# A change to a kernel

A Trainium2 kernel in Tile. Each change is traced through the code before it is run; then its result is given, and at the end why.

## The reference

~~~python
import numpy as np
def setup_inputs():
    m, k, n = 2048, 2048, 2048
    return {
        "a": np.random.randn(m, k).astype(np.float32),
        "b": np.random.randn(k, n).astype(np.float32),
        "gamma": np.random.randn(n).astype(np.float32),
        "eps": np.float32(1e-5),
    }
def reference(a: np.ndarray, b: np.ndarray, gamma: np.ndarray, eps: np.float32) -> np.ndarray:
    x = np.matmul(a, b)
    rms = np.sqrt(np.mean(x ** 2, axis=-1, keepdims=True) + eps)
    return (gamma * x / rms).astype(np.float32)
import numpy as _np_drawn
_drawn = setup_inputs
def setup_inputs():
    _np_drawn.random.seed(86419146)
    return _drawn()
~~~

## The kernel

This version passes the check below.

~~~python
from contextlib import ExitStack
import concourse.bass as bass
import concourse.tile as tile
from concourse import bass_utils, mybir
from concourse._compat import with_exitstack
from concourse.masks import make_identity
FP32 = mybir.dt.float32
BF16 = mybir.dt.bfloat16
FP16 = mybir.dt.float16
I32 = mybir.dt.int32
ACTF = mybir.ActivationFunctionType
ALU = mybir.AluOpType
@with_exitstack
def kernel_body(
    ctx: ExitStack,
    tc: tile.TileContext,
    a: bass.AP,
    b: bass.AP,
    gamma: bass.AP,
    eps: float,
    out: bass.AP,
):
    nc = tc.nc
    P = 128
    M, K = a.shape
    _, N = b.shape
    KT = K // P
    KP = KT // 2
    W2 = 2 * P
    MB = M // P
    CH = 512
    NCH = N // CH
    HALF = N // 2
    HB = 4
    NG = MB // 2
    G0 = HB // 2
    ctx.enter_context(tc.manual_schedule())
    consts = ctx.enter_context(tc.tile_pool(name="consts", bufs=1))
    a_pool = ctx.enter_context(tc.tile_pool(name="a_pool", bufs=2))
    sq_pool = ctx.enter_context(tc.tile_pool(name="sq_pool", bufs=1))
    stat_pool = ctx.enter_context(tc.tile_pool(name="stat_pool", bufs=4))
    msq_pool = ctx.enter_context(tc.tile_pool(name="msq_pool", bufs=8))
    ps_t = ctx.enter_context(tc.tile_pool(name="ps_t", bufs=1, space=bass.MemoryType.PSUM))
    ps_a = ctx.enter_context(tc.tile_pool(name="ps_a", bufs=7, space=bass.MemoryType.PSUM))
    inv_sqrt_n = 1.0 / float(N) ** 0.5
    early = consts.tile([P, 6 * 2048], BF16, name="early")
    head_at = consts.tile([P, KT, HB, P], BF16, name="head_at")
    raw = [[consts.tile([P, 2, HALF], BF16, name=f"b_{j}_{kp}") for kp in range(KP)]
           for j in range(2)]
    t_left = consts.tile([P, 3, KP, CH], BF16, name="t_left")
    t_right = early.rearrange("p (s k n) -> p s k n", s=3, k=KP)
    sums = [t_left, t_right]
    a0f = early[:, 0:2048].bitcast(FP32).rearrange("p (r k) -> p r k", r=HB)
    NAH = 6
    ah_slot = [early[:, 6144 + s * 1024:6144 + (s + 1) * 1024].rearrange("p (r k) -> p r k", r=HB)
               for s in range(NAH)]
    at_even = consts.tile([P, 2, KT, P], FP16, name="at_even")
    at_odd = (head_at.rearrange("p t r m -> p (t r m)").bitcast(FP16)
              [:, 0:2 * K].rearrange("p (b t m) -> p b t m", b=2, t=KT))
    x_slot = [consts.tile([P, HALF], FP32, name=f"x_{n}") for n in range(8)]
    spare = head_at.rearrange("p t r m -> p (t r m)")[:, K:2 * K].bitcast(FP32)
    spare = [spare[:, 0:CH], consts.tile([P, CH], FP32, name="t_first")]
    def a16_slot(mb):
        flat = head_at.rearrange("p t r m -> p (t r m)").bitcast(FP16)
        return flat[:, (2 + mb % 2) * K:(3 + mb % 2) * K]
    s_sum = {s: consts.tile([P, KP, P], FP16, name=f"s_{s}") for s in (1, 2, 5, 6, 7)}
    def at(mb):
        return (at_even, at_odd)[(mb // 2) % 2][:, mb % 2]
    for h, queue in enumerate((nc.sync, nc.scalar)):
        queue.dma_start(out=a0f[:, 2 * h:2 * h + 2, :],
                        in_=a[2 * h * P:(2 * h + 2) * P, 0:W2].rearrange("(r p) k -> p r k", p=P))
    def ah(kp):
        return ah_slot[(kp - 1) % NAH]
    def load_b(j, kp):
        for t in range(2):
            lo = kp * W2 + t * P
            nc.gpsimd.dma_start(out=raw[j][kp][:, t, :],
                                in_=b[lo:lo + P, j * HALF:(j + 1) * HALF])
    def load_head(kp):
        nc.gpsimd.dma_start(
            out=ah(kp),
            in_=a[0:HB * P, kp * W2:(kp + 1) * W2].rearrange("(r p) k -> p r k", p=P))
        load_b(0, kp)
    a32 = {}
    def load_half(mb, h):
        if h == 0:
            a32[mb] = a_pool.tile([P, K], FP32, name="a32")
        nc.gpsimd.dma_start(out=a32[mb][:, h * HALF:(h + 1) * HALF],
                            in_=a[mb * P:(mb + 1) * P, h * HALF:(h + 1) * HALF])
    def load_block(mb):
        a32[mb] = a_pool.tile([P, K], FP32, name="a32")
        nc.gpsimd.dma_start(out=a32[mb], in_=a[mb * P:(mb + 1) * P, :])
    pace = consts.tile([P, 1], FP32, name="pace")
    def wait_for(src):
        nc.gpsimd.tensor_copy(out=pace, in_=src)
    load_b(0, 0)
    identity_f = t_left[:, 2, KP - 1, 0:2 * P].bitcast(FP32)
    make_identity(nc, identity_f)
    load_head(1)
    for kp in range(2, 4):
        load_head(kp)
    warm = sq_pool.tile([P, 2 * CH], BF16, name="sq")
    nc.vector.memset(warm, 0.0)
    nc.vector.memset(pace, 1.0)
    nc.scalar.activation(out=pace, in_=pace, func=ACTF.Sqrt)
    identity = consts.tile([P, P], BF16, name="identity")
    nc.vector.tensor_copy(out=identity, in_=identity_f)
    identity_h = consts.tile([P, P], FP16, name="identity_h")
    nc.vector.tensor_copy(out=identity_h, in_=identity_f)
    warm_bank = ps_a.tile([P, CH], FP32, name="acc")
    for _ in range(8):
        nc.tensor.matmul(warm_bank, warm[:, 0:P], warm[:, 0:CH], start=True, stop=True)
    gamma_sb = consts.tile([P, N], FP32, name="gamma_sb")
    def transpose_first():
        bank = [ps_t.tile([P, CH], FP32, name="tbank"), ps_a.tile([P, CH], FP32, name="acc")]
        view = [b.rearrange("p (r m) -> p r m", r=HB) for b in bank]
        for t in range(2):
            for r in range(HB):
                nc.tensor.matmul(view[t][:, r, :], a0f[:, r, t * P:(t + 1) * P], identity_f,
                                 is_transpose=True, start=(r == 0), stop=(r == HB - 1))
        for t, copy in enumerate((nc.vector.tensor_copy, nc.scalar.copy)):
            for h in range(2):
                copy(out=head_at[:, t, 2 * h:2 * h + 2, :], in_=view[t][:, 2 * h:2 * h + 2, :])
    def transpose_head(kp):
        bank = ps_t.tile([P, CH], FP32, name="tbank")
        view = bank.bitcast(BF16).rearrange("p (t r m) -> p t r m", t=2, r=HB)
        for t in range(2):
            for r in range(HB):
                nc.tensor.matmul(
                    view[:, t, r, :], ah(kp)[:, r, t * P:(t + 1) * P], identity,
                    is_transpose=True,
                    start=(t == 0 and r == 0), stop=(t == 1 and r == HB - 1),
                )
        nc.vector.tensor_copy(out=head_at[:, 2 * kp:2 * kp + 2, :, :], in_=view)
    a16 = {}
    def transpose_half(mb, g, own_bank):
        if own_bank:
            bank = ps_t.tile([P, CH], FP32, name="tbank")
        else:
            bank = ps_a.tile([P, CH], FP32, name="acc")
        view = bank.bitcast(FP16).rearrange("p (g m) -> p g m", m=P)
        for n in range(8):
            kt = g * 8 + n
            nc.tensor.matmul(
                view[:, n, :], a16[mb][:, kt * P:(kt + 1) * P], identity_h,
                is_transpose=True, start=(n == 0), stop=(n == 7),
            )
        return view
    def take_transposed(mb, g, view, copy):
        copy(out=at(mb)[:, g * 8:(g + 1) * 8, :], in_=view)
    def transpose_dma(mb):
        nc.sync.dma_start_transpose(at(mb), a16[mb])
    msq = {}
    n_sq = {}
    def new_msq(mb):
        msq[mb] = msq_pool.tile([P, NCH + 1], FP32, name="msq")
        n_sq[mb] = 0
    for mb in range(HB):
        new_msq(mb)
        nc.gpsimd.memset(msq[mb][:, NCH - 1:NCH], 0.0)
        nc.gpsimd.memset(msq[mb][:, NCH:], float(eps))
    norm = {}
    factor = {}
    def row_norm(mb):
        n2 = stat_pool.tile([P, 2], FP32, name="n2")
        for h in range(2):
            junk = sq_pool.tile([P, 2 * CH], BF16, name="sq")
            nc.scalar.activation(out=junk, in_=a32[mb][:, h * HALF:(h + 1) * HALF],
                                 func=ACTF.Square, scale=2.0 ** -8, accum_out=n2[:, h:h + 1])
        norm[mb] = stat_pool.tile([P, 1], FP32, name="norm")
        nc.scalar.activation(out=norm[mb], in_=n2[:, 0:1], func=ACTF.Sqrt, bias=n2[:, 1:2],
                             scale=1.0)
    def row_factor(mb):
        s = stat_pool.tile([P, 1], FP32, name="s")
        nc.vector.tensor_scalar_max(out=s, in0=norm.pop(mb), scalar1=1e-18)
        nc.vector.reciprocal(out=s, in_=s)
        nc.vector.tensor_single_scalar(out=s.bitcast(I32), in_=s.bitcast(I32),
                                       scalar=0x7F800000, op=ALU.bitwise_and)
        new_msq(mb)
        nc.vector.tensor_scalar(out=msq[mb][:, NCH:], in0=s, scalar1=s, scalar2=float(eps),
                                op0=ALU.mult, op1=ALU.mult)
        factor[mb] = s
    def row_apply(mb):
        a16[mb] = a16_slot(mb)
        if mb < HB + 2:
            nc.vector.tensor_scalar_mul(out=a16[mb], in0=a32.pop(mb), scalar1=factor.pop(mb))
        else:
            nc.scalar.activation(out=a16[mb], in_=a32.pop(mb), func=ACTF.Copy,
                                 scale=factor.pop(mb))
    def quarter(g, r, c):
        if g < G0:
            return head_at[:, c::2, 2 * g + r, :]
        return at(2 * g + r)[:, c::2, :]
    def sum_of(g, s):
        return s_sum[s].bitcast(BF16) if g < G0 else s_sum[s]
    def a_sums(g, which, lo=0, hi=KP):
        a11, a12, a21, a22 = (quarter(g, r, c) for r in range(2) for c in range(2))
        terms = {1: (a11, a22, ALU.add), 2: (a21, a22, ALU.add), 5: (a11, a12, ALU.add),
                 6: (a21, a11, ALU.subtract), 7: (a12, a22, ALU.subtract)}
        for s in which:
            x, y, op = terms[s]
            nc.vector.tensor_tensor(out=sum_of(g, s)[:, lo:hi, :], in0=x[:, lo:hi, :],
                                    in1=y[:, lo:hi, :], op=op)
    def b_quarter(j, kp, r, c):
        return raw[j][kp][:, r, c * CH:(c + 1) * CH]
    def b_sums(j, kp):
        b11, b12, b21, b22 = (b_quarter(j, kp, r, c) for r in range(2) for c in range(2))
        for n, (x, y, op) in enumerate(((b11, b22, ALU.add), (b12, b22, ALU.subtract),
                                        (b21, b11, ALU.subtract))):
            nc.vector.tensor_tensor(out=sums[j][:, n, kp, :], in0=x, in1=y, op=op)
    def b_sums_in_place(j, kp):
        flat = raw[j][kp].rearrange("p t n -> p (t n)").rearrange("p (q n) -> p q n", q=4)
        nc.vector.tensor_tensor(out=flat[:, 1:3, :], in0=flat[:, 1:3, :], in1=flat[:, 0::3, :],
                                op=ALU.add)
    def product_matmul(g, j, m, bank, kp, start=True):
        lhsT = {3: quarter(g, 0, 0), 4: quarter(g, 1, 1)}[m] if m in (3, 4) else sum_of(g, m)
        rhs = {1: lambda: sums[j][:, 0, kp, :], 2: lambda: b_quarter(j, kp, 0, 0),
               3: lambda: sums[j][:, 1, kp, :], 4: lambda: sums[j][:, 2, kp, :],
               5: lambda: b_quarter(j, kp, 1, 1), 6: lambda: b_quarter(j, kp, 0, 1),
               7: lambda: b_quarter(j, kp, 1, 0)}[m]()
        nc.tensor.matmul(bank, lhsT[:, kp, :], rhs,
                         start=(start and kp == 0), stop=(kp == KP - 1),
                         skip_group_check=not start)
    def product(g, j, m, bank, start=True, within={}):
        for kp in range(KP):
            for work in within.get(kp, ()):
                work()
            product_matmul(g, j, m, bank, kp, start)
    x_half = {}
    n_x = [0]
    def square(mb, src):
        c = n_sq[mb]
        n_sq[mb] += 1
        sq = sq_pool.tile([P, 2 * CH], BF16, name="sq")
        nc.scalar.activation(out=sq[:, 0:CH], in_=src, func=ACTF.Square,
                             scale=inv_sqrt_n, accum_out=msq[mb][:, c:c + 1])
    def square_half(mb, h):
        c = n_sq[mb]
        n_sq[mb] += 1
        sq = sq_pool.tile([P, 2 * CH], BF16, name="sq")
        nc.scalar.activation(out=sq, in_=x_tile(mb, h), func=ACTF.Square,
                             scale=inv_sqrt_n, accum_out=msq[mb][:, c:c + 1])
    def x_tile(mb, h):
        if (mb, h) not in x_half:
            n = n_x[0]
            n_x[0] += 1
            if n < 8:
                slot = n
            else:
                g = n // 4
                slot = ((0, 4, 1, 5), (0, 1, 4, 5))[g // 2 % 2 == 0][n % 4] + 2 * (g % 2)
            x_half[mb, h] = x_slot[slot]
        return x_half[mb, h]
    def x_chunk(mb, c):
        return x_tile(mb, c // 2)[:, (c % 2) * CH:(c % 2 + 1) * CH]
    rms_of = {}
    def take_rms(mb):
        tot = stat_pool.tile([P, 1], FP32, name="tot")
        nc.vector.reduce_sum(out=tot, in_=msq.pop(mb), axis=mybir.AxisListType.X)
        rms_of[mb] = stat_pool.tile([P, 1], FP32, name="rms")
        nc.scalar.activation(out=rms_of[mb], in_=tot, func=ACTF.Sqrt)
    def inverse(rms):
        r = stat_pool.tile([P, 1], FP32, name="r")
        nc.vector.reciprocal(out=r, in_=rms)
        return r
    def inverse_rms(last, partial):
        rms = stat_pool.tile([P, 1], FP32, name="rms")
        nc.scalar.activation(out=rms, in_=last, func=ACTF.Sqrt, bias=partial, scale=1.0)
        return inverse(rms)
    def rows(mb, lo, hi):
        return out[mb * P:(mb + 1) * P, lo:hi]
    inverse_of = {}
    def scale(mb, order=(0, 1)):
        if mb not in inverse_of:
            if mb not in rms_of:
                take_rms(mb)
            inverse_of[mb] = inverse(rms_of.pop(mb))
        for h in order:
            x = x_half[mb, h]
            nc.vector.scalar_tensor_tensor(
                out=x, in0=x, scalar=inverse_of[mb], in1=gamma_sb[:, h * HALF:(h + 1) * HALF],
                op0=ALU.mult, op1=ALU.mult)
    def store(mb, order=(0, 1)):
        for h in order:
            nc.sync.dma_start(out=rows(mb, h * HALF, (h + 1) * HALF), in_=x_half.pop((mb, h)))
    def finish(mb, order=(0, 1)):
        for h in order:
            scale(mb, (h,))
            store(mb, (h,))
    def head_rhs(c, kt):
        return raw[c // 2][kt // 2][:, kt % 2, (c % 2) * CH:(c % 2 + 1) * CH]
    def head_matmul(bank, r, c, kt):
        nc.tensor.matmul(bank, head_at[:, kt, r, :], head_rhs(c, kt),
                         start=(kt == 0), stop=(kt == KT - 1))
    def new_bank():
        return ps_a.tile([P, CH], FP32, name="acc")
    later = [("b", kp) for kp in range(KP)] + [("a", n) for n in range(4)]
    def load_later(n):
        for _ in range(min(n, len(later))):
            kind, which = later.pop(0)
            load_b(1, which) if kind == "b" else load_half(HB + which // 2, which % 2)
    def stream(groups, kp, before=(), when=None):
        order = [(g, kt) for kt in (2 * kp, 2 * kp + 1) for g in groups]
        if kp == KP - 1 or (kp == 0 and not before):
            order.sort(key=lambda x: groups.index(x[0]))
        for n, (g, kt) in enumerate(order):
            if n == (when or len(groups)):
                for work in before:
                    work()
            if kt == 0:
                banks[g] = new_bank()
            head_matmul(banks[g], *g, kt)
    def stream_in_parts(g, kp):
        part = ps_t.tile([P, CH], FP32, name="tbank")
        for t in range(2):
            nc.tensor.matmul(part, head_at[:, 2 * kp + t, g[0], :], head_rhs(g[1], 2 * kp + t),
                             start=(t == 0), stop=(t == 1))
        x = x_chunk(*g)
        if kp == 0:
            nc.scalar.copy(out=x, in_=part)
        else:
            nc.vector.tensor_tensor(out=x, in0=part, in1=x, op=ALU.add)
    def evict(groups, on_vector):
        for n, g in enumerate(groups):
            copy = nc.vector.tensor_copy if n in on_vector else nc.scalar.copy
            copy(out=x_chunk(*g), in_=banks[g])
    PAIR = G0 - 1
    groups1 = [(r, c) for r in range(HB) for c in range(2)][:-1]
    last1 = (HB - 1, 1)
    banks = {}
    for r in range(HB):
        x_tile(r, 0)
    early_sums = {4: ((2,), 0, 6), 5: ((5,), 0, 7), 6: ((1,), 0, KP)}
    transpose_first()
    for kp in range(KP):
        if kp + 4 < KP:
            load_head(kp + 4)
        else:
            load_later(1)
        before = [lambda: transpose_head(kp + 1)] if kp + 1 < KP else []
        if kp in early_sums:
            before.append(lambda: a_sums(PAIR, *early_sums[kp]))
        stream(groups1, kp, before, len(groups1) + 5 if kp == 0 else None)
        if kp == KP - 1:
            evict(groups1, (1, 3, 5))
        stream_in_parts(last1, kp)
        if kp > 0:
            b_sums(0, kp - 1)
        if 0 < kp < KP - 2:
            b_sums_in_place(0, kp - 1)
    load_later(2)
    squares = groups1 + [last1]
    plain = [(r, c) for r in range(2) for c in (2, 3)]
    pair = {}
    def pair_matmul(m, kp):
        if kp == 0:
            pair[m] = new_bank()
        product_matmul(PAIR, 1, m, pair[m], kp)
    def stream_right(kp):
        def plain_matmuls(order):
            for g, kt in order:
                if kt == 0:
                    banks[g] = new_bank()
                head_matmul(banks[g], *g, kt)
        first, second = ([(g, 2 * kp + t) for g in plain] for t in range(2))
        if kp == 0:
            plain_matmuls(x for both in zip(first, second) for x in both)
            pair_matmul(2, kp)
            pair_matmul(5, kp)
            return
        if kp == KP - 1:
            pair_matmul(1, kp - 1)
        plain_matmuls(first)
        pair_matmul(2, kp)
        plain_matmuls(second)
        pair_matmul(5, kp)
        pair_matmul(1, kp if kp == KP - 1 else kp - 1)
    for kp in range(KP):
        load_later(1)
        b_sums(1, kp)
        stream_right(kp)
        square(squares[kp][0], x_chunk(*squares[kp]))
        if kp > 0:
            b_sums_in_place(1, kp - 1)
        if kp == 0:
            b_sums(0, KP - 1)
            b_sums_in_place(0, KP - 3)
        if kp == 1:
            b_sums_in_place(0, KP - 2)
            b_sums_in_place(0, KP - 1)
        if kp == 2:
            a_sums(PAIR, (2,), 6, KP)
            a_sums(PAIR, (5,), 7, KP)
        if kp in (3, 4):
            a_sums(PAIR, ((7, 6)[kp - 3],))
    nc.gpsimd.dma_start(out=gamma_sb, in_=gamma.partition_broadcast(P))
    load_block(HB + 2)
    load_block(HB + 3)
    r2, r3 = HB - 2, HB - 1
    for r in range(HB):
        x_tile(r, 1)
    x11, x12, x21, x22 = (x_chunk(r, c) for r in (r2, r3) for c in (2, 3))
    nc.scalar.copy(out=x22, in_=pair[2])
    nc.vector.tensor_tensor(out=x22, in0=pair[5], in1=x22, op=ALU.add)
    evict(plain, (2, 3))
    b_sums_in_place(1, KP - 1)
    product(PAIR, 1, 4, pair[2], start=False)
    row_norm(HB)
    row_norm(HB + 1)
    nc.vector.tensor_tensor(out=x22, in0=pair[1], in1=x22, op=ALU.subtract)
    row_factor(HB)
    product(PAIR, 1, 3, pair[5], start=False)
    row_apply(HB)
    nc.scalar.copy(out=x21, in_=pair[2])
    row_factor(HB + 1)
    row_apply(HB + 1)
    p7 = new_bank()
    turned = {}
    def turn(mb, g):
        turned[mb, g] = transpose_half(mb, g, g == 0)
    product(PAIR, 1, 7, p7, within={5: [lambda: turn(HB, 0)]})
    turn(HB, 1)
    for g in range(2):
        take_transposed(HB, g, turned[HB, g], nc.scalar.copy)
    nc.scalar.copy(out=x12, in_=pair[5])
    p6 = new_bank()
    product(PAIR, 1, 6, p6)
    a_sums(G0, (5,))
    for g in range(2):
        turn(HB + 1, g)
        take_transposed(HB + 1, g, turned[HB + 1, g], nc.vector.tensor_copy)
    square_half(0, 1)
    square_half(1, 1)
    take_rms(0)
    a_sums(G0, (2, 1))
    def pair_sums():
        nc.vector.tensor_tensor(out=x11, in0=x22, in1=x21, op=ALU.add)
        nc.vector.tensor_tensor(out=x22, in0=x22, in1=x12, op=ALU.add)
    def pair_ends():
        nc.vector.tensor_tensor(out=x11, in0=p7, in1=x11, op=ALU.add)
        nc.vector.tensor_tensor(out=x22, in0=p6, in1=x22, op=ALU.add)
    late = []
    def last_squares():
        while late:
            square(*late.pop(0))
    def group_half(g, j, hooks):
        ra, rb = 2 * g, 2 * g + 1
        c1, c2 = 2 * j, 2 * j + 1
        def at_hook(n):
            for work in hooks.get(n, ()):
                work()
        x11, x12, x21, x22 = (x_chunk(ra, c1), x_chunk(ra, c2), x_chunk(rb, c1), x_chunk(rb, c2))
        first = (g, j) == (G0, 0)
        c, t = spare if first else (x22, x22)
        at_hook(0)
        p2, p5 = new_bank(), new_bank()
        one, two = ((5, p5), (2, p2)) if first else ((2, p2), (5, p5))
        product(g, j, *one)
        nc.scalar.copy(out=c, in_=one[1])
        last_squares()
        at_hook(1)
        product(g, j, *two)
        nc.vector.tensor_tensor(out=t, in0=two[1], in1=c, op=ALU.add)
        at_hook(2)
        p1 = new_bank()
        product(g, j, 1, p1)
        nc.vector.tensor_tensor(out=t, in0=p1, in1=t, op=ALU.subtract)
        at_hook(3)
        product(g, j, 4, p2, start=False)
        nc.scalar.copy(out=x21, in_=p2)
        square(rb, x21)
        nc.vector.tensor_tensor(out=x11, in0=t, in1=x21, op=ALU.add)
        at_hook(4)
        product(g, j, 3, p5, start=False)
        nc.scalar.copy(out=x12, in_=p5)
        square(ra, x12)
        nc.vector.tensor_tensor(out=t, in0=t, in1=x12, op=ALU.add)
        at_hook(5)
        p7 = new_bank()
        product(g, j, 7, p7)
        nc.vector.tensor_tensor(out=x11, in0=p7, in1=x11, op=ALU.add)
        late.append((ra, x11))
        at_hook(6)
        p6 = new_bank()
        product(g, j, 6, p6)
        nc.vector.tensor_tensor(out=x22, in0=p6, in1=t, op=ALU.add)
        late.append((rb, x22))
        at_hook(7)
    def load_after(g, mb):
        wait_for(at(2 * g + 3)[:, KT - 1, 0:1] if g == G0 else x_chunk(2 * g + 1, 1)[:, 0:1])
        load_block(mb)
    def hooks_of(g, j):
        hooks = {n: [] for n in range(8)}
        nxt = 2 * g + 2
        def hook(n, work, *args):
            hooks[n].append(lambda: work(*args))
        def apply(mb):
            row_apply(mb)
            transpose_dma(mb)
        more = g + 1 < NG
        if j == 0:
            if g == G0:
                hook(0, finish, 0, (1,))
                hook(1, row_norm, nxt)
                hook(1, take_rms, 1)
                hook(2, row_factor, nxt)
                hook(2, finish, 0, (0,))
                hook(2, apply, nxt)
                hook(2, row_norm, nxt + 1)
                hook(2, a_sums, g, (7, 6))
                hook(2, finish, 1, (1, 0))
                hook(2, row_factor, nxt + 1)
                hook(2, pair_sums)
                hook(2, pair_ends)
                hook(4, apply, nxt + 1)
                hook(7, square_half, r2, 1)
            else:
                done = [2 * g - 2, 2 * g - 1]
                if g == G0 + 1:
                    done.insert(0, r3)
                else:
                    hook(1, row_norm, nxt)
                for mb in done:
                    hook(1, take_rms, mb)
                hook(2, row_factor, nxt)
                hook(2, apply, nxt)
                if g == G0 + 1:
                    hook(2, finish, r3)
                hook(2, row_norm, nxt + 1)
                hook(3, scale, 2 * g - 2)
                hook(3, row_factor, nxt + 1)
                hook(4, apply, nxt + 1)
                hook(4, store, 2 * g - 2)
        else:
            if g == G0:
                hook(1, take_rms, r2)
                hook(1, square_half, r3, 1)
                hook(2, finish, r2, (1, 0))
            else:
                hook(2, finish, 2 * g - 1)
            if more:
                hook(3, a_sums, g + 1, (2, 5, 1))
                hook(6, a_sums, g + 1, (7,))
                hook(7, a_sums, g + 1, (6,))
            if g + 2 < NG:
                hook(0, load_after, g, nxt + 2)
                if g == G0:
                    hook(2, wait_for, x_slot[HB + r2][:, 0:1])
                    hook(2, load_block, nxt + 3)
                    hook(5, row_norm, nxt + 2)
                else:
                    hook(0, load_block, nxt + 3)
        return hooks
    def last_group():
        g = NG - 1
        ra, rb = 2 * g, 2 * g + 1
        x11, x12, x21, x22 = ([x_chunk(mb, 2 * j + c) for j in range(2)]
                              for mb in (ra, rb) for c in range(2))
        xa, xb = x_tile(ra, 0), x_tile(rb, 0)
        gam = [gamma_sb[:, c * CH:(c + 1) * CH] for c in range(NCH)]
        gam_left = gamma_sb[:, 0:HALF]
        t = x22
        def partial(mb):
            m = msq[mb]
            part = stat_pool.tile([P, 1], FP32, name="part")
            nc.vector.tensor_scalar(out=part, in0=m[:, 0:1], scalar1=m[:, 1:2],
                                    scalar2=m[:, NCH:], op0=ALU.add, op1=ALU.add)
            return part
        def plus(part, mb, c):
            both = stat_pool.tile([P, 1], FP32, name="both")
            nc.vector.tensor_tensor(out=both, in0=part, in1=msq[mb][:, c:c + 1], op=ALU.add)
            return both
        def add(out, in0, in1, op=ALU.add):
            nc.vector.tensor_tensor(out=out, in0=in0, in1=in1, op=op)
        def scaled_gamma(x, src, r, gamma_of_x):
            nc.vector.scalar_tensor_tensor(out=x, in0=src, scalar=r, in1=gamma_of_x,
                                           op0=ALU.mult, op1=ALU.mult)
        def by_r(x, r):
            nc.scalar.activation(out=x, in_=x, func=ACTF.Copy, scale=r)
        p4 = []
        for j in range(2):
            p5, p1 = new_bank(), new_bank()
            p4.append(new_bank())
            product(g, j, 5, p5)
            nc.scalar.copy(out=t[j], in_=p5)
            last_squares()
            product(g, j, 1, p1)
            add(t[j], p1, t[j], ALU.subtract)
            if j == 0:
                finish(2 * g - 2)
            product(g, j, 4, p4[j])
            nc.scalar.copy(out=x21[j], in_=p4[j])
            add(x11[j], t[j], x21[j])
            if j == 0:
                finish(2 * g - 1)
            product(g, j, 3, p5, start=False)
            nc.scalar.copy(out=x12[j], in_=p5)
            square(ra, x12[j])
            add(t[j], x11[j], x12[j])
            p7 = new_bank()
            product(g, j, 7, p7)
            add(x11[j], p7, x11[j])
            square(ra, x11[j])
            if j == 0:
                product(g, j, 2, p4[j], start=False)
                nc.scalar.copy(out=x21[j], in_=p4[j])
                square(rb, x21[j])
                add(t[j], t[j], x21[j], ALU.subtract)
                pre_a = partial(ra)
                add(xa, xa, gam_left, ALU.mult)
                add(x21[j], x21[j], gam[0], ALU.mult)
        r_a = inverse_rms(msq[ra][:, NCH - 1:NCH], plus(pre_a, ra, 2))
        by_r(xa, r_a)
        nc.sync.dma_start(out=rows(ra, 0, HALF), in_=xa)
        p6 = new_bank()
        product(g, 0, 6, p6)
        add(x22[0], p6, t[0])
        square(rb, x22[0])
        nc.gpsimd.tensor_tensor(out=x22[0], in0=x22[0], in1=gam[1], op=ALU.mult)
        scaled_gamma(x_tile(ra, 1), x_tile(ra, 1), r_a, gamma_sb[:, HALF:])
        nc.sync.dma_start(out=rows(ra, HALF, N), in_=x_tile(ra, 1))
        product(g, 1, 2, p4[1], start=False)
        add(t[1], t[1], p4[1], ALU.subtract)
        square(rb, p4[1])
        pre_b = partial(rb)
        right = a_pool.tile([P, K], FP32, name="a32")[:, 0:HALF]
        half_sq = stat_pool.tile([P, 2], FP32, name="n2")
        halves = [slice(0, CH // 2), slice(CH // 2, CH)]
        p6 = [new_bank()[:, 0:CH // 2] for _ in halves]
        for bank, col in zip(p6, halves):
            for kp in range(KP):
                nc.tensor.matmul(bank, s_sum[6][:, kp, :], b_quarter(1, kp, 0, 1)[:, col],
                                 start=(kp == 0), stop=(kp == KP - 1))
        for h, col in enumerate(halves):
            add(x22[1][:, col], p6[h], t[1][:, col])
            nc.gpsimd.tensor_tensor(out=right[:, CH:][:, col], in0=x22[1][:, col],
                                    in1=gam[3][:, col], op=ALU.mult)
            sq = sq_pool.tile([P, 2 * CH], BF16, name="sq")
            nc.scalar.activation(out=sq[:, 0:CH // 2], in_=x22[1][:, col], func=ACTF.Square,
                                 scale=inv_sqrt_n, accum_out=half_sq[:, h:h + 1])
        part = stat_pool.tile([P, 1], FP32, name="part")
        nc.vector.tensor_scalar(out=part, in0=half_sq[:, 0:1], scalar1=pre_b,
                                scalar2=msq[rb][:, 2:3], op0=ALU.add, op1=ALU.add)
        add(right[:, 0:CH], p4[1], gam[2], ALU.mult)
        r_b = inverse_rms(half_sq[:, 1:2], part)
        by_r(right[:, 0:CH], r_b)
        nc.vector.tensor_scalar_mul(out=xb[:, 0:CH], in0=xb[:, 0:CH], scalar1=r_b)
        nc.sync.dma_start(out=rows(rb, 0, CH), in_=xb[:, 0:CH])
        nc.vector.tensor_scalar_mul(out=right[:, CH:], in0=right[:, CH:], scalar1=r_b)
        nc.sync.dma_start(out=rows(rb, HALF, N), in_=right)
        nc.vector.tensor_scalar_mul(out=xb[:, CH:], in0=xb[:, CH:], scalar1=r_b)
        nc.scalar.dma_start(out=rows(rb, CH, HALF), in_=xb[:, CH:])
    for g in range(G0, NG - 1):
        for j in range(2):
            group_half(g, j, hooks_of(g, j))
    last_group()
_INS = ['a', 'b', 'gamma', 'eps']
_OUTS = [((2048, 2048), 'float32')]
_NUMBERS = {'eps': 9.999999747378752e-06}
def kernel(**inputs):
    import numpy as _np
    import concourse.bacc as _bacc
    import concourse.tile as _tile
    from concourse import mybir as _mybir
    from concourse.bass_utils import run_bass_kernel_spmd as _run
    nc = _bacc.Bacc("TRN2", target_bir_lowering=False, num_devices=1)
    arrays, args = {}, []
    for name in _INS:
        if name in _NUMBERS:
            args.append(_NUMBERS[name])
            continue
        a = _np.ascontiguousarray(inputs[name])
        if a.dtype.kind in "iu":
            a = a.astype(_np.int64)
        arrays[f"in_{name}_dram"] = a
        args.append(nc.dram_tensor(f"in_{name}_dram", a.shape, _mybir.dt.from_np(a.dtype), kind="ExternalInput").ap())
    for i, (shape, dtype) in enumerate(_OUTS):
        dt = _mybir.dt.from_np(_np.dtype(dtype))
        args.append(nc.dram_tensor(f"out_{i}_dram", shape, dt, kind="ExternalOutput").ap())
    with _tile.TileContext(nc) as tc:
        kernel_body(tc, *args)
    r = _run(nc, [arrays], core_ids=[0])
    got = tuple(r.results[0][f"out_{i}_dram"] for i in range(len(_OUTS)))
    return got[0]
~~~

## The check

Each version is built for the chip and then run in the instruction-level simulator with its race detector on. The run must end, and the outputs must be finite and agree with the reference within bounds. A version can fail by a data race, a semaphore race, a deadlock, NaN or inf, wrong values, a read of memory that it has not written, or a refusal by the build. The simulator fills memory that was never written with NaN and refuses most reads of bytes that still belong to an earlier tile. Tile gives a tile its slot at its first write; tiles of one tag take their slots in the order in which the code first writes them, while other ready work may be reordered; a deadlock over slots is found when the kernel is built.

## Change 1, to the kernel above

~~~diff
--- before.py
+++ after.py
@@ -61,6 +61,8 @@
     spare = head_at.rearrange("p t r m -> p (t r m)")[:, K:2 * K].bitcast(FP32)
     spare = [spare[:, 0:CH], consts.tile([P, CH], FP32, name="t_first")]
     def a16_slot(mb):
+        if mb == HB:
+            return gamma_sb[:, 0:HALF].bitcast(FP16)
         flat = head_at.rearrange("p t r m -> p (t r m)").bitcast(FP16)
         return flat[:, (2 + mb % 2) * K:(3 + mb % 2) * K]
     s_sum = {s: consts.tile([P, KP, P], FP16, name=f"s_{s}") for s in (1, 2, 5, 6, 7)}
@@ -340,7 +342,7 @@
         before = [lambda: transpose_head(kp + 1)] if kp + 1 < KP else []
         if kp in early_sums:
             before.append(lambda: a_sums(PAIR, *early_sums[kp]))
-        stream(groups1, kp, before, len(groups1) + 5 if kp == 0 else None)
+        stream(groups1, kp, before, len(groups1) + (5 if kp == 0 else 3))
         if kp == KP - 1:
             evict(groups1, (1, 3, 5))
         stream_in_parts(last1, kp)
@@ -393,39 +395,45 @@
             a_sums(PAIR, (5,), 7, KP)
         if kp in (3, 4):
             a_sums(PAIR, ((7, 6)[kp - 3],))
-    nc.gpsimd.dma_start(out=gamma_sb, in_=gamma.partition_broadcast(P))
+    def load_gamma(j):
+        half = slice(j * HALF, (j + 1) * HALF)
+        nc.gpsimd.dma_start(out=gamma_sb[:, half], in_=gamma[half].partition_broadcast(P))
+    load_gamma(1)
     load_block(HB + 2)
-    load_block(HB + 3)
     r2, r3 = HB - 2, HB - 1
     for r in range(HB):
         x_tile(r, 1)
     x11, x12, x21, x22 = (x_chunk(r, c) for r in (r2, r3) for c in (2, 3))
     nc.scalar.copy(out=x22, in_=pair[2])
     nc.vector.tensor_tensor(out=x22, in0=pair[5], in1=x22, op=ALU.add)
-    evict(plain, (2, 3))
+    evict(plain[:2], (0, 1))
+    row_norm(HB)
+    row_norm(HB + 1)
+    evict(plain[2:3], ())
+    row_factor(HB)
+    row_apply(HB)
     b_sums_in_place(1, KP - 1)
     product(PAIR, 1, 4, pair[2], start=False)
-    row_norm(HB)
-    row_norm(HB + 1)
-    nc.vector.tensor_tensor(out=x22, in0=pair[1], in1=x22, op=ALU.subtract)
-    row_factor(HB)
     product(PAIR, 1, 3, pair[5], start=False)
-    row_apply(HB)
     nc.scalar.copy(out=x21, in_=pair[2])
     row_factor(HB + 1)
     row_apply(HB + 1)
+    evict(plain[3:], (0,))
     p7 = new_bank()
     turned = {}
     def turn(mb, g):
         turned[mb, g] = transpose_half(mb, g, g == 0)
     product(PAIR, 1, 7, p7, within={5: [lambda: turn(HB, 0)]})
     turn(HB, 1)
+    load_gamma(0)
+    load_block(HB + 3)
     for g in range(2):
         take_transposed(HB, g, turned[HB, g], nc.scalar.copy)
     nc.scalar.copy(out=x12, in_=pair[5])
     p6 = new_bank()
     product(PAIR, 1, 6, p6)
     a_sums(G0, (5,))
+    nc.vector.tensor_tensor(out=x22, in0=pair[1], in1=x22, op=ALU.subtract)
     for g in range(2):
         turn(HB + 1, g)
         take_transposed(HB + 1, g, turned[HB + 1, g], nc.vector.tensor_copy)
~~~

### Trace

1. Hunks in order.
   - `a16_slot(HB)` now returns `gamma_sb[:, 0:HALF].bitcast(FP16)` instead of `head_at` bytes.
   - `stream` gets `when` = 10 for kp > 0, formerly 7; this moves `transpose_head` (tag `tbank`) and the early `a_sums`.
   - The gamma load is split: `load_gamma(1)` stays, while `load_gamma(0)` and `load_block(HB + 3)` move after `turn(HB, 1)`.
   - `evict(plain, (2, 3))` is split into three parts.
   - `row_norm(4)`, `row_norm(5)`, `row_factor(4)` and `row_apply(4)` move ahead of products 4 and 3.
   - The `pair[1]` subtract into x22 moves behind `a_sums(G0, (5,))`.

2. Shape and name of the new slot. HALF = 1024 fp32 is 4096 bytes, or 2048 fp16 = K, so `a16[4]` has the shape [128, 2048] that `transpose_half` indexes up to `kt` = 15. `gamma_sb` is bound before the first `row_apply(HB)`, and the closure resolves it at call time. The write is a vector `tensor_scalar_mul` from fp32 to fp16 in SBUF, which is legal for that engine. `a16_slot(5)` still gives `flat[3K:4K]`, and blocks 6 and up keep their old places.

3. Can the gamma bytes be mixed up with block 4? `load_gamma(1)` writes columns 1024–2047 only, disjoint from `a16[4]`. In code order the left half is written by `row_apply(4)`, read by `turn(HB, 0)` inside product 7 and by `turn(HB, 1)`, and then written by `load_gamma(0)`. All go through the one tile `gamma_sb`, so the DMA carries a write-after-read edge to the PE transposes. The first gamma reader of the left half is `finish(0, (0,))` in hook 2 of G0, later in the code. `finish(0, (1,))` in hook 0 reads the right half. No reader precedes the load.

4. Does the gpsimd queue lock up? Its order is `load_gamma(1)`, `load_block(6)`, `load_gamma(0)`, `load_block(7)`.
   - `a_pool` has two slots, holding a32[4] and a32[5]. `load_block(6)` waits for the last reader of a32[4], `row_apply(4)` on the vector engine.
   - That waits for `row_factor(4)`, the scalar `row_norm(4)` and a32[4], whose halves were queued earlier: `later` holds 12 entries and the calls allow 4 + 2 + 8 = 14.
   - `load_gamma(0)` waits for the PE's turns. `load_block(7)` waits for `row_apply(5)`.

   None of these producers needs a later gpsimd instruction, so there is no cycle.

5. `row_apply(5)` writes `head_at` bytes for kt 12..15, which `quarter(PAIR, …)` reads in products 4 and 3. It still stands after both products in the code, so the write-after-read edge holds. `row_apply(4)` stands before them but now touches only gamma bytes, so the early move does not damage `head_at`. Products 7 and 6 read `s_sum`, not `head_at`.

6. PSUM: seven `acc` banks hold plain (0,2), (0,3), (1,2), (1,3) and pair 2, 5, 1. The next `acc` tiles are p7, turn(4,1), p6 and turn(5,1).
   - Freed for them: plain 0 and 1 on the vector engine, plain 2 on scalar after the two row norms, plain 3 on vector after `row_apply(5)`.
   - `row_apply(5)` waits for products 4 and 3, which precede p7 on the PE. Even if p7 took plain 3's slot, nothing circular forms.
   - `evict(plain[2:3], ())` picks scalar; `evict(plain[3:], (0,))` picks vector, since `n` restarts at 0. All four chunks are copied, each from its own key in `banks`.

7. The delayed subtract: could `pair[1]`'s bank be wanted by something that the subtract waits for? On vector it follows `a_sums(G0, (5,))`, which needs `at(4)`, filled by scalar after `turn(HB, 1)`. On the PE, `turn(HB, 1)` comes after product 7 and before product 6. The banks for p7 and turn(4,1) can come from plain 0 and 1, released without it. G0's p5, p2 and p1 come after. No loop.

8. Value of x22: `copy(pair[2])` and `pair[5] + x22` still precede products 4 and 3, which accumulate into those banks with `start=False`. The subtract gives pair[1] − (p2 + p5), and the next x22 use is `pair_sums` in hook 2, later on the same engine. Nothing writes x22 or `pair[1]` between. Copying x21 from `pair[2]` after product 4 and x12 from `pair[5]` after product 3 is unchanged. Two engines touching one bank are ordered by tile dependencies; the Trainium skill's page on PSUM warns that a same-bank, same-quadrant overlap is an error even between reads. The eviction reads and the product writes here are of different banks or ordered pairs.

9. Row norms earlier: `sq` has one slot, and its users are all scalar activations after the memset. `norm`, `n2` and `s` have four slots, and blocks 4 and 5 keep their order. `new_msq(4)` and `new_msq(5)` are still made in that order, against eight slots. `b_sums_in_place(1, 7)` still follows the plain matmuls and precedes products 7 and 6, which need the modified quarters.

10. Stream trips.
   - kp = 0: `when` stays 12.
   - kp = 1: the order has 14 entries and n reaches 10, so `transpose_head(2)` runs once, before `stream_in_parts` takes `tbank`. Its reader is vector, and the following tile waits for it.
   - kp = 4: `transpose_head(5)` precedes `a_sums(…, 0, 6)`, which needs kt up to 11, just written.
   - kp = 6: `transpose_head(7)` supplies kt 14 and 15 for the full `a_sums` of 1.
   - kp = 7: `before` is empty.

   Lambdas are called inside their own trip, so `kp` is right.

11. `gamma[half].partition_broadcast(P)` slices a 1-D access pattern of 1024 elements, matching `gamma_sb[:, half]`. SBUF use does not grow.

12. Weighing: the riskiest new access is the left gamma half being lent to block 4. It is closed by `load_gamma(0)` standing after `turn(HB, 1)` and before `finish(0, (0,))`, on one tracked tile. No fault was found, so the forecast is that the check passes.

Verdict before the run: it passes the check (chance of passing: 90 in 100).

### Result

The version passed the check. It also gave the right result on a Trainium2 chip.

## Why change 1 passed

A near version gave wrong values:

~~~text
output 0 (2048, 2048): relative error 4.946e-01 (under 2e-2 is asked for); farthest at (379, 1869): 16.7686767578125 for -4.760427474975586
~~~

From that version to this one:

~~~diff
--- before.py
+++ after.py
@@ -62,4 +62,6 @@
     spare = [spare[:, 0:CH], consts.tile([P, CH], FP32, name="t_first")]
     def a16_slot(mb):
+        if mb == HB:
+            return gamma_sb[:, 0:HALF].bitcast(FP16)
         flat = head_at.rearrange("p t r m -> p (t r m)").bitcast(FP16)
         return flat[:, (2 + mb % 2) * K:(3 + mb % 2) * K]
@@ -341,5 +343,5 @@
         if kp in early_sums:
             before.append(lambda: a_sums(PAIR, *early_sums[kp]))
-        stream(groups1, kp, before, len(groups1) + 3)
+        stream(groups1, kp, before, len(groups1) + (5 if kp == 0 else 3))
         if kp == KP - 1:
             evict(groups1, (1, 3, 5))
@@ -394,7 +396,9 @@
         if kp in (3, 4):
             a_sums(PAIR, ((7, 6)[kp - 3],))
-    nc.gpsimd.dma_start(out=gamma_sb, in_=gamma.partition_broadcast(P))
+    def load_gamma(j):
+        half = slice(j * HALF, (j + 1) * HALF)
+        nc.gpsimd.dma_start(out=gamma_sb[:, half], in_=gamma[half].partition_broadcast(P))
+    load_gamma(1)
     load_block(HB + 2)
-    load_block(HB + 3)
     r2, r3 = HB - 2, HB - 1
     for r in range(HB):
@@ -403,17 +407,17 @@
     nc.scalar.copy(out=x22, in_=pair[2])
     nc.vector.tensor_tensor(out=x22, in0=pair[5], in1=x22, op=ALU.add)
-    evict(plain[:3], (0, 1, 2))
+    evict(plain[:2], (0, 1))
     row_norm(HB)
     row_norm(HB + 1)
-    evict(plain[3:], ())
+    evict(plain[2:3], ())
     row_factor(HB)
     row_apply(HB)
     b_sums_in_place(1, KP - 1)
     product(PAIR, 1, 4, pair[2], start=False)
-    nc.vector.tensor_tensor(out=x22, in0=pair[1], in1=x22, op=ALU.subtract)
     product(PAIR, 1, 3, pair[5], start=False)
     nc.scalar.copy(out=x21, in_=pair[2])
     row_factor(HB + 1)
     row_apply(HB + 1)
+    evict(plain[3:], (0,))
     p7 = new_bank()
     turned = {}
@@ -422,4 +426,6 @@
     product(PAIR, 1, 7, p7, within={5: [lambda: turn(HB, 0)]})
     turn(HB, 1)
+    load_gamma(0)
+    load_block(HB + 3)
     for g in range(2):
         take_transposed(HB, g, turned[HB, g], nc.scalar.copy)
@@ -428,4 +434,5 @@
     product(PAIR, 1, 6, p6)
     a_sums(G0, (5,))
+    nc.vector.tensor_tensor(out=x22, in0=pair[1], in1=x22, op=ALU.subtract)
     for g in range(2):
         turn(HB + 1, g)
~~~

The riskiest move is `row_apply(HB)`, which now stands ahead of `product(PAIR, 1, 4, ...)` and `product(PAIR, 1, 3, ...)`. Both products take their stationary operand straight from `head_at` through `quarter`.

Under the old slot rule, block 4 has `2 + mb % 2` = 2, so its fp16 rows land in flat elements 2K to 3K. One kt takes 512 elements, so these are kt 8 to 11, that is kp 4 and 5 of both products. In the passing kernel before the change, `row_apply(HB)` stood after both products.

The near version kept that slot with the early apply. In program order the products therefore read rows of block 4, as fp16 bits taken for bf16. The dependency tracker orders the accesses faithfully, so the result is finite and wrong. The message's farthest element fits: row 379 lies in block 2 and column 1869 in chunk 3, which is the x12 that product 3 feeds.

The line that prevents it is `return gamma_sb[:, 0:HALF].bitcast(FP16)`. Only `load_gamma(1)` runs before the apply, and it writes the other half. `load_gamma(0)` follows `turn(HB, 1)`, the last read of block 4's copy, and precedes `finish(0, (0,))`. The deciding rule, program order over shared bytes, comes from the code.

The trace in hindsight. The forecast was right. Step 5 decided it: `row_apply(4)` "now touches only gamma bytes", while `row_apply(5)`, writing kt 12 to 15, still follows both products. Step 3 closed the other side, the reload of the left half. One statement is false. Step 9 says of `sq` that "its users are all scalar activations after the memset"; the eight `warm_bank` matmuls on the tensor engine also read that tile after the memset. The recounted 12 entries against the 14 that the `load_later` calls allow, the seven `acc` banks and the `when` values 12 and 10 hold. The pass settles the slot and queue doubts of steps 4, 6 and 7 for the build and the simulator; the separate chip run also gave the right result. No step rested on left-out lines.

To carry over. When a write into reused storage is moved ahead of matmuls, map its flat range onto the indices those matmuls still read. If the storage is then lent elsewhere, check that the lender's own load falls after the last borrowed read and before its first real use.
